# A change to a kernel

A Trainium2 kernel in Tile for eight cores. Each change is traced through the code before it is run; then its result is given, and at the end why.

## The reference

~~~python
import jax, jax.numpy as jnp
from jax import lax
import numpy as np
D_MODEL = 1024
BATCH = 1
SEQ = 256
DEPTH = 2
N_MIXERS = 2
N_HEADS = 16
HEAD_DIM = D_MODEL // N_HEADS
MOBA_BLOCK = 256
MOBA_TOPK = 3
Q_CHUNK = 128
POOL_WINDOWS = (2, 4, 8, 16)
N_POOL_GROUPS = len(POOL_WINDOWS)
POOL_GROUP_DIM = D_MODEL // N_POOL_GROUPS
D_FF = ((8 * D_MODEL // 3 + 127) // 128) * 128
N_ATTN_LAYERS = (DEPTH + N_MIXERS - 1) // N_MIXERS
N_POOL_LAYERS = DEPTH // N_MIXERS
EPS = 1e-6
NEG = -1e30
kernel_name = "hybrid_moba_pool_macaron"
def rmsnorm(x, g):
    xf = x.astype(jnp.float32)
    y = xf * lax.rsqrt(jnp.mean(xf * xf, axis=-1, keepdims=True) + EPS)
    return (y * g.astype(jnp.float32)).astype(x.dtype)
def swiglu(h, w_gate, w_up, w_down):
    return (jax.nn.silu(h @ w_gate) * (h @ w_up)) @ w_down
def alibi_slopes(n_heads):
    return jnp.exp2(-8.0 * jnp.arange(1, n_heads + 1, dtype=jnp.float32) / n_heads)
def moba_attention(h, w_qkv, w_o):
    B, S, D = h.shape
    H, dh, BS = N_HEADS, HEAD_DIM, MOBA_BLOCK
    qkv = h @ w_qkv
    q, k, v = jnp.split(qkv, 3, axis=-1)
    q = q.reshape(B, S, H, dh).astype(jnp.float32) * (dh ** -0.5)
    k = k.reshape(B, S, H, dh).astype(jnp.float32)
    v = v.reshape(B, S, H, dh).astype(jnp.float32)
    nb = -(-S // BS)
    pad = nb * BS - S
    k_pad = jnp.pad(k, ((0, 0), (0, pad), (0, 0), (0, 0)))
    v_pad = jnp.pad(v, ((0, 0), (0, pad), (0, 0), (0, 0)))
    k_blk = k_pad.reshape(B, nb, BS, H, dh).transpose(0, 3, 1, 2, 4)
    v_blk = v_pad.reshape(B, nb, BS, H, dh).transpose(0, 3, 1, 2, 4)
    k_mean = jnp.mean(k_blk, axis=3)
    slopes = alibi_slopes(H)
    n_sel = min(MOBA_TOPK, nb)
    b_ix = jnp.arange(B)[:, None, None, None]
    h_ix = jnp.arange(H)[None, None, :, None]
    def chunk(ci):
        t0 = ci * Q_CHUNK
        qc = lax.dynamic_slice_in_dim(q, t0, Q_CHUNK, axis=1)
        tpos = t0 + jnp.arange(Q_CHUNK, dtype=jnp.int32)
        j = t0 // BS
        gate = jnp.einsum('bchd,bhnd->bchn', qc, k_mean)
        gate = jnp.where(jnp.arange(nb) < j, gate, NEG)
        _, sel = lax.top_k(gate, n_sel)
        valid = jnp.arange(n_sel) < j
        kg = k_blk[b_ix, h_ix, sel]
        vg = v_blk[b_ix, h_ix, sel]
        kpos_sel = sel[..., None] * BS + jnp.arange(BS, dtype=jnp.int32)
        dist_sel = (tpos[None, :, None, None, None] - kpos_sel).astype(jnp.float32)
        s_sel = jnp.einsum('bchd,bchksd->bchks', qc, kg)
        s_sel = s_sel - slopes[None, None, :, None, None] * dist_sel
        s_sel = jnp.where(valid[None, None, None, :, None], s_sel, NEG)
        k_own = lax.dynamic_slice_in_dim(k_pad, j * BS, BS, axis=1)
        v_own = lax.dynamic_slice_in_dim(v_pad, j * BS, BS, axis=1)
        kpos_own = j * BS + jnp.arange(BS, dtype=jnp.int32)
        dist_own = tpos[:, None] - kpos_own[None, :]
        s_own = jnp.einsum('bchd,bshd->bchs', qc, k_own)
        s_own = s_own - slopes[None, None, :, None] * dist_own.astype(jnp.float32)[None, :, None, :]
        s_own = jnp.where((dist_own >= 0)[None, :, None, :], s_own, NEG)
        scores = jnp.concatenate([s_sel.reshape(B, Q_CHUNK, H, n_sel * BS), s_own], axis=-1)
        p = jax.nn.softmax(scores, axis=-1)
        p_sel = p[..., :n_sel * BS].reshape(B, Q_CHUNK, H, n_sel, BS)
        o = (jnp.einsum('bchks,bchksd->bchd', p_sel, vg)
             + jnp.einsum('bchs,bshd->bchd', p[..., n_sel * BS:], v_own))
        return o
    outs = lax.map(chunk, jnp.arange(S // Q_CHUNK, dtype=jnp.int32))
    o = outs.transpose(1, 0, 2, 3, 4).reshape(B, S, D).astype(h.dtype)
    return o @ w_o
def pool_mixer(h, w_pool, scale):
    B, S, D = h.shape
    G = POOL_GROUP_DIM
    hf = h.astype(jnp.float32)
    csum = jnp.concatenate([jnp.zeros((B, 1, D), jnp.float32), lax.cumsum(hf, axis=1)], axis=1)
    t = jnp.arange(S, dtype=jnp.int32)
    groups = []
    for g, w in enumerate(POOL_WINDOWS):
        c = csum[:, :, g * G:(g + 1) * G]
        lo = jnp.maximum(t + 1 - w, 0)
        win_sum = c[:, 1:] - c[:, lo]
        cnt = jnp.minimum(t + 1, w).astype(jnp.float32)
        groups.append(win_sum / cnt[None, :, None] - hf[:, :, g * G:(g + 1) * G])
    y = jnp.stack(groups, axis=2).astype(h.dtype)
    y = jnp.einsum('bsgc,gce->bsge', y, w_pool).reshape(B, S, D)
    return y * scale
def setup_float32(seed: int = 0) -> dict:
    key = jax.random.key(0)
    ks = jax.random.split(key, 11)
    f32 = jnp.float32
    x = jax.random.normal(ks[0], (BATCH, SEQ, D_MODEL), f32)
    ln_gains = 1.0 + 0.02 * jax.random.normal(ks[1], (DEPTH, 3, D_MODEL), f32)
    ffn_w_gate = jax.random.normal(ks[2], (DEPTH, 2, D_MODEL, D_FF), f32) * D_MODEL ** -0.5
    ffn_w_up = jax.random.normal(ks[3], (DEPTH, 2, D_MODEL, D_FF), f32) * D_MODEL ** -0.5
    ffn_w_down = jax.random.normal(ks[4], (DEPTH, 2, D_FF, D_MODEL), f32) * D_FF ** -0.5
    attn_w_qkv = jax.random.normal(ks[5], (N_ATTN_LAYERS, D_MODEL, 3 * D_MODEL), f32) * D_MODEL ** -0.5
    attn_w_o = jax.random.normal(ks[6], (N_ATTN_LAYERS, D_MODEL, D_MODEL), f32) * D_MODEL ** -0.5
    pool_w = jax.random.normal(ks[7], (N_POOL_LAYERS, N_POOL_GROUPS, POOL_GROUP_DIM, POOL_GROUP_DIM), f32) * POOL_GROUP_DIM ** -0.5
    pool_scale = 1.0 + 0.1 * jax.random.normal(ks[8], (N_POOL_LAYERS, D_MODEL), f32)
    final_gain = 1.0 + 0.02 * jax.random.normal(ks[9], (D_MODEL,), f32)
    return {"x": x, "ln_gains": ln_gains, "ffn_w_gate": ffn_w_gate, "ffn_w_up": ffn_w_up,
            "ffn_w_down": ffn_w_down, "attn_w_qkv": attn_w_qkv, "attn_w_o": attn_w_o,
            "pool_w": pool_w, "pool_scale": pool_scale, "final_gain": final_gain}
def reference_float32(x, ln_gains, ffn_w_gate, ffn_w_up, ffn_w_down, attn_w_qkv, attn_w_o, pool_w, pool_scale, final_gain):
    for i in range(DEPTH):
        h = rmsnorm(x, ln_gains[i, 0])
        x = x + 0.5 * swiglu(h, ffn_w_gate[i, 0], ffn_w_up[i, 0], ffn_w_down[i, 0])
        h = rmsnorm(x, ln_gains[i, 1])
        m = i // N_MIXERS
        if i % N_MIXERS == 0:
            x = x + moba_attention(h, attn_w_qkv[m], attn_w_o[m])
        else:
            x = x + pool_mixer(h, pool_w[m], pool_scale[m])
        h = rmsnorm(x, ln_gains[i, 2])
        x = x + 0.5 * swiglu(h, ffn_w_gate[i, 1], ffn_w_up[i, 1], ffn_w_down[i, 1])
    return rmsnorm(x, final_gain)
_drawn_inputs = setup_float32
def setup_float32(seed=0):
    import zlib
    import numpy as np
    out = dict(_drawn_inputs(seed))
    spreads = {}
    factors = {}
    for name, (base, spread) in spreads.items():
        noise = np.random.default_rng([zlib.crc32(name.encode()), seed]).standard_normal(out[name].shape)
        drawn = base * np.exp(spread * noise) if base else spread * noise
        out[name] = __import__('jax').numpy.asarray(drawn.astype(out[name].dtype))
    for name, factor in factors.items():
        out[name] = (out[name] * factor).astype(out[name].dtype)
    return out
def setup_inputs():
    return {k: jnp.asarray(v).astype(jnp.bfloat16) for k, v in setup_float32(0).items()}
def reference(**inputs):
    out = reference_float32(**{k: v.astype(jnp.float32) for k, v in inputs.items()})
    return jax.tree.map(lambda v: v.astype(jnp.bfloat16), out)
~~~

## The kernel

This version passes the check below.

~~~python
import numpy as np
from concourse import mybir
import concourse.bass as bass
AX = ("core_a", "core_b", "hbm")
D, S, DFF, F = 1024, 256, 2816, 352
EPS = 1e-6
BF = mybir.dt.bfloat16
FP = mybir.dt.float32
ACT = mybir.ActivationFunctionType
ALU = mybir.AluOpType
ENG = mybir.EngineType
def input_shard_spec():
    return {
        "x": (None, None, AX),
        "ln_gains": (None, None, AX),
        "ffn_w_gate": (None, None, None, AX),
        "ffn_w_up": (None, None, None, AX),
        "ffn_w_down": (None, None, AX, None),
        "attn_w_o": (None, None, AX),
        "pool_w": (None, ("core_a", "core_b"), None, "hbm"),
        "pool_scale": (None, AX),
        "final_gain": (AX,),
    }
def _alibi_table():
    q = np.arange(128)[:, None]
    k = np.arange(256)[None, :]
    dist = 128 + q - k
    t = np.zeros((8, 128, 2, 256), np.float32)
    for c in range(8):
        for i in range(2):
            slope = np.float32(2.0 ** (-8.0 * (2 * c + i + 1) / 16))
            t[c, :, i, :] = np.where(dist >= 0, -slope * dist.astype(np.float32), np.float32(-1e30))
    return t
def _pool_table(np_bf):
    t = np.arange(128)[:, None]
    tp = np.arange(128)[None, :]
    out = np.zeros((8, 128, 3, 128), np.float32)
    for c in range(8):
        w = (2, 4, 8, 16)[c // 2]
        d = tp - t
        inwin = (d >= 0) & (d < w)
        out[c, :, 0, :] = np.where(inwin, 1.0 / np.minimum(tp + 1, w), 0.0) - (d == 0)
        out[c, :, 1, :] = np.where(inwin, 1.0 / w, 0.0) - (d == 0)
        d2 = d + 128
        out[c, :, 2, :] = np.where((d2 >= 0) & (d2 < w), 1.0 / w, 0.0)
    return out.astype(np_bf)
def kernel(tc, ins, outs):
    nc = tc.nc
    np_bf = mybir.dt.np(BF) if hasattr(mybir.dt, "np") else None
    if np_bf is None:
        import ml_dtypes
        np_bf = ml_dtypes.bfloat16
    ident_np = np.eye(128, dtype=np.float32)
    t_alibi = nc.inline_tensor(_alibi_table(), name="alibi_tab")
    t_pool = nc.inline_tensor(_pool_table(np_bf), name="pool_tab")
    t_idb = nc.inline_tensor(np.concatenate([ident_np, 0.5 * ident_np], 1).astype(np_bf), name="ident_tab")
    t_idf = nc.inline_tensor(ident_np, name="identf_tab")
    out = outs[0]
    with tc.sbuf_pool(name="sb", bufs=1) as sb, tc.psum_pool(name="ps", bufs=1) as ps:
        cnt = [0]
        ROT = dict(snd=3, s=1, pr=2, dgs=2, ptb=2, o=2, sq=2, xg=4, res=4, resg=4, dg=2, rb=4, gs=2, sl=2, s2=2, a=2,
                   ms=4, rc=4, ot=2, sf=2, junk=2, ssrow=4)
        def T(shape, dt, nm):
            cnt[0] += 1
            if nm in ROT:
                return sb.tile(shape, dt, name=f"{nm}_{cnt[0]}", tag=nm, bufs=ROT[nm])
            return sb.tile(shape, dt, name=f"{nm}_{cnt[0]}")
        def P(shape, tag, dt=FP, bufs=1):
            cnt[0] += 1
            return ps.tile(shape, dt, name=f"p{tag}_{cnt[0]}", tag=tag, bufs=bufs)
        pid = nc.sync.partition_id()
        idb = T([128, 256], BF, "idb")
        idf = T([128, 128], FP, "idf")
        ident, halfid = idb[:, 0:128], idb[:, 128:256]
        onesf = T([128, 128], FP, "onesf")
        onesb = T([128, 1], BF, "onesb")
        mhalf = T([128, 1], FP, "mhalf")
        ones1 = T([1, 128], BF, "ones1")
        xin = [T([128, 128], BF, "xin") for _ in range(2)]
        grow = T([8, 128], BF, "grow")
        gfrow = T([1, 128], BF, "gfrow")
        gcol = T([128, 8], FP, "gcol")
        psg = T([128, 1], FP, "psg")
        gfb = T([128, 128], FP, "gfb")
        alibi = T([128, 2, 256], FP, "alibi")
        pmat = T([128, 3, 128], BF, "pmat")
        wg = [T([128, 8, 384], BF, f"wg{f}") for f in range(4)]
        wu = [T([128, 8, 384], BF, f"wu{f}") for f in range(4)]
        wd = [T([128, 3, 1024], BF, f"wd{f}") for f in range(4)]
        wqkv = T([128, 8, 3, 128], BF, "wqkv")
        wo = T([128, 8, 128], BF, "wo")
        wpool = T([128, 2, 128], BF, "wpool")
        RX = [[T([128, 8, 128], BF, f"rx{n}") for _ in range(2)] for n in range(6)]
        RS = [[T([8, 128], BF, f"rs{n}") for _ in range(2)] for n in range(6)]
        RA = [[T([128, 8, 128], BF, f"ra{n}") for _ in range(2)] for n in range(4)]
        RO = [T([128, 8, 128], BF, "ro") for _ in range(2)]
        RF = [T([128, 8, 65], FP, "rf") for _ in range(2)]
        recvs = [t[:] for g in RX + RS + RA for t in g] + [t[:] for t in RO + RF]
        dma = nc.sync.dma_start
        dma(out=xin[0][:], in_=ins["x"][0, 0:128, :])
        nc.scalar.dma_start(out=idb[:], in_=t_idb[:, :])
        dma(out=xin[1][:], in_=ins["x"][0, 128:256, :])
        nc.scalar.dma_start(out=grow[0:6, :], in_=ins["ln_gains"][:, :, :].rearrange("l i f -> (l i) f"))
        nc.scalar.dma_start(out=grow[6:7, :], in_=ins["pool_scale"][:, :])
        nc.scalar.dma_start(out=idf[:], in_=t_idf[:, :])
        def load_ffn(f):
            l, i = f // 2, f % 2
            g = ins["ffn_w_gate"][l, i].rearrange("(k p) f -> p k f", p=128)
            u = ins["ffn_w_up"][l, i].rearrange("(k p) f -> p k f", p=128)
            for q in range(4):
                dma(out=wg[f][:, 2 * q:2 * q + 2, 0:F], in_=g[:, 2 * q:2 * q + 2, :])
                if f == 0:
                    dma(out=wu[f][:, 2 * q:2 * q + 2, 0:F], in_=u[:, 2 * q:2 * q + 2, :])
            if f != 0:
                for q in range(4):
                    dma(out=wu[f][:, 2 * q:2 * q + 2, 0:F], in_=u[:, 2 * q:2 * q + 2, :])
            for kt in range(3):
                n = 128 if kt < 2 else 96
                dma(out=wd[f][0:n, kt, :], in_=ins["ffn_w_down"][l, i, kt * 128:kt * 128 + n, :])
        load_ffn(0)
        wq_src = ins["attn_w_qkv"][0].rearrange("(k p) f -> p k f", p=128)
        for j in range(3):
            for q in range(2):
                dma(out=wqkv[:, 4 * q:4 * q + 4, j, :], in_=wq_src[:, 4 * q:4 * q + 4, bass.ds(pid * 128 + j * 1024, 128)])
        dma(out=alibi[:], in_=t_alibi[bass.ds(pid, 1)].rearrange("o p a b -> (o p) a b"))
        dma(out=wo[:], in_=ins["attn_w_o"][0].rearrange("(k p) f -> p k f", p=128))
        load_ffn(1)
        load_ffn(2)
        dma(out=wpool[:], in_=ins["pool_w"][0, 0].rearrange("(k p) f -> p k f", p=128))
        dma(out=pmat[:], in_=t_pool[bass.ds(pid, 1)].rearrange("o p a b -> (o p) a b"))
        dma(out=gfrow[:], in_=ins["final_gain"][:].unsqueeze(0))
        load_ffn(3)
        nc.vector.memset(onesf[:], 1.0)
        nc.vector.memset(onesb[:], 1.0)
        nc.vector.memset(ones1[:], 1.0)
        nc.vector.memset(mhalf[:], -0.5)
        for f in range(4):
            nc.vector.memset(wg[f][:, :, F:384], 0.0)
            nc.vector.memset(wu[f][:, :, F:384], 0.0)
        pid_pe = nc.tensor.partition_id()
        grp2 = nc.tensor.snap((pid_pe // 2) * 2) if hasattr(nc.tensor, "snap") else (pid_pe // 2) * 2
        groups = [list(range(8))]
        with tc.collective(replica_groups=groups, shared_outs=recvs, sems=36) as cc, \
                tc.manual_schedule(engines={ENG.PE, ENG.Activation, ENG.DVE, ENG.Pool}):
            sem_i = [0]
            def bcast(dst, src, **kw):
                s = cc.sems[sem_i[0]]
                sem_i[0] += 1
                inc = cc.remote_dma_broadcast_einops(dst, src, remote_sem=s, **kw)
                cc.wait_inc(s, inc, acquire=[dst])
            res = [None, None]
            resg = [None, None]
            rcol = [None, None]
            rbc = [None, None]
            def publish(n, h):
                sq = T([128, 128], BF, "sq")
                nc.scalar.activation(out=sq[:], in_=res[h][:], func=ACT.Square)
                p = P([1, 128], "m", bufs=2)
                nc.tensor.matmul(p[:], lhsT=onesb[:], rhs=sq[:], start=True, stop=True)
                row = T([1, 128], BF, "ssrow")
                nc.vector.tensor_copy(out=row[:], in_=p[:])
                bcast(RS[n][h][:], row[:], repeat="R p f -> S (R p) f")
            def new_x(n, h, p, col, addg):
                xg = T([128, 128], BF, "xg")
                nc.vector.scalar_tensor_tensor(out=xg[:], in0=p, scalar=col, in1=addg, op0=ALU.mult, op1=ALU.add)
                bcast(RX[n][h][:], xg[:], repeat="R p f -> S p R f")
            def prep_resg(n, h):
                rg = T([128, 128], FP, "resg")
                nc.vector.tensor_scalar(out=rg[:], in0=res[h][:], scalar1=gcol[:, n:n + 1], scalar2=None, op0=ALU.mult)
                resg[h] = rg
            def start_x(h):
                p = P([128, 128], "s", dt=BF, bufs=2)
                nc.tensor.transpose(p[:], xin[h][:], ident)
                r = T([128, 128], FP, "res")
                xg = T([128, 128], BF, "xg")
                nc.vector.tensor_scalar(out=xg[:], in0=p[:], scalar1=gcol[:, 0:1], scalar2=None, op0=ALU.mult)
                bcast(RX[0][h][:], xg[:], repeat="R p f -> S p R f")
                nc.vector.tensor_copy(out=r[:], in_=p[:])
                res[h] = r
                publish(0, h)
            def rstd_a(n, h):
                p = P([128, 1], "m", bufs=2)
                nc.tensor.matmul(p[:], lhsT=RS[n][h][:], rhs=onesb[0:8, :], start=True, stop=True)
                v = T([128, 1], FP, "ms")
                nc.vector.tensor_scalar(out=v[:], in0=p[:], scalar1=1.0 / D, scalar2=EPS, op0=ALU.mult, op1=ALU.add)
                rc = T([128, 1], FP, "rc")
                nc.gpsimd.tensor_tensor(out=rc[:], in0=v[:], in1=mhalf[:], op=ALU.pow)
                rcol[h] = rc
            def rstd_b(n, h):
                dg = T([128, 128], FP, "dg")
                nc.vector.tensor_scalar(out=dg[:], in0=idf[:], scalar1=rcol[h][:], scalar2=None, op0=ALU.mult)
                p = P([128, 128], "m", bufs=2)
                nc.tensor.matmul(p[:], lhsT=onesf[:], rhs=dg[:], start=True, stop=True)
                rb = T([128, 128], FP, "rb")
                nc.scalar.activation(out=rb[:], in_=p[:], func=ACT.Copy)
                rbc[h] = rb
            def ffn_gu(f, n, h):
                x = RX[n][h]
                G = P([128, 3, 128], "g")
                U = P([128, 3, 128], "u")
                a = T([128, 3, 128], BF, "a")
                def mm(dst, w, m):
                    for k in range(8):
                        nc.tensor.matmul(dst[:, m, :], lhsT=w[:, k, m * 128:(m + 1) * 128], rhs=x[:, k, :], start=k == 0, stop=k == 7)
                mm(G, wg[f], 0)
                rstd_a(n, h)
                yield
                mm(G, wg[f], 1)
                yield
                rstd_b(n, h)
                mm(G, wg[f], 2)
                rb3 = rbc[h][:].unsqueeze(1).to_broadcast([128, 3, 128])
                gs = T([128, 3, 128], BF, "gs")
                nc.vector.tensor_tensor(out=gs[:], in0=G[:], in1=rb3, op=ALU.mult)
                sl = T([128, 3, 128], BF, "sl")
                nc.scalar.activation(out=sl[:], in_=gs[:], func=ACT.Silu)
                s2 = T([128, 3, 128], BF, "s2")
                nc.vector.tensor_tensor(out=s2[:], in0=sl[:], in1=rb3, op=ALU.mult)
                yield
                for m in range(3):
                    mm(U, wu[f], m)
                    nc.vector.tensor_tensor(out=a[:, m, :], in0=U[:, m, :], in1=s2[:, m, :], op=ALU.mult)
                    yield
                yield a
            def ffn_down(f, h, a):
                snd = T([128, 8, 128], BF, "snd")
                for half in range(2):
                    d = P([128, 4, 128], f"d{half}")
                    for jj in range(4):
                        j = half * 4 + jj
                        for kt in range(3):
                            n = 128 if kt < 2 else 96
                            nc.tensor.matmul(d[:, jj, :], lhsT=wd[f][0:n, kt, j * 128:(j + 1) * 128], rhs=a[0:n, kt, :], start=kt == 0, stop=kt == 2)
                    if half == 0:
                        nc.scalar.activation(out=snd[:, 0:4, :], in_=d[:], func=ACT.Copy)
                    else:
                        nc.vector.tensor_copy(out=snd[:, 4:6, :], in_=d[:, 0:2, :])
                        nc.scalar.activation(out=snd[:, 6:8, :], in_=d[:, 2:4, :], func=ACT.Copy)
                bcast(RA[f][h][:], snd[:], rearrange="R P S F -> S P R F")
            def ffn_sum(f, n, h):
                p = P([128, 128], "s", bufs=2)
                for r in range(8):
                    nc.tensor.matmul(p[:], lhsT=halfid, rhs=RA[f][h][:, r, :], start=r == 0, stop=r == 7)
                new_x(n, h, p[:], gcol[:, n:n + 1], resg[h][:])
                r2 = T([128, 128], FP, "res")
                nc.vector.tensor_tensor(out=r2[:], in0=p[:], in1=res[h][:], op=ALU.add)
                res[h] = r2
                publish(n, h)
            kT = T([128, 256], BF, "kT")
            vv = [T([128, 128], BF, "v") for _ in range(2)]
            qT = [T([128, 128], BF, "qT") for _ in range(2)]
            def attn_qkv(n, h):
                x = RX[n][h]
                pq = P([128, 3, 128], "g")
                for j in (0, 1):
                    for k in range(8):
                        nc.tensor.matmul(pq[:, j, :], lhsT=wqkv[:, k, j, :], rhs=x[:, k, :], start=k == 0, stop=k == 7)
                    if j == 0:
                        rstd_a(n, h)
                rstd_b(n, h)
                for k in range(8):
                    nc.tensor.matmul(pq[:, 2, :], lhsT=x[:, k, :], rhs=wqkv[:, k, 2, :], start=k == 0, stop=k == 7)
                nc.vector.tensor_tensor(out=qT[h][:], in0=pq[:, 0, :], in1=rbc[h][:], op=ALU.mult)
                nc.vector.tensor_tensor(out=kT[:, h * 128:(h + 1) * 128], in0=pq[:, 1, :], in1=rbc[h][:], op=ALU.mult)
                nc.scalar.activation(out=vv[h][:], in_=pq[:, 2, :], func=ACT.Copy, scale=rcol[h][:])
            def attn_core(h):
                nk = 128 * (h + 1)
                s = T([128, 2, 256], FP, "s")
                mx = T([128, 2], FP, "mx")
                nmx = T([128, 2], FP, "nmx")
                sm = T([128, 2], FP, "sm")
                rr = T([128, 2], FP, "rr")
                pr = T([128, 2, 256], BF, "pr")
                dgs = T([128, 2, 128], BF, "dgs")
                pss = []
                for i in range(2):
                    p = P([128, 256], "d%d" % i)
                    nc.tensor.matmul(p[:, 0:nk], lhsT=qT[h][64 * i:64 * i + 64, :], rhs=kT[64 * i:64 * i + 64, 0:nk], start=True, stop=True)
                    pss.append(p)
                for i in range(2):
                    nc.vector.scalar_tensor_tensor(out=s[:, i, 0:nk], in0=pss[i][:, 0:nk], scalar=0.125, in1=alibi[:, i, 256 - nk:256], op0=ALU.mult, op1=ALU.add)
                    nc.vector.tensor_reduce(out=mx[:, i:i + 1], in_=s[:, i, 0:nk], axis=mybir.AxisListType.X, op=ALU.max)
                    nc.vector.tensor_scalar(out=nmx[:, i:i + 1], in0=mx[:, i:i + 1], scalar1=-1.0, scalar2=None, op0=ALU.mult)
                    nc.scalar.activation(out=pr[:, i, 0:nk], in_=s[:, i, 0:nk], func=ACT.Exp, bias=nmx[:, i:i + 1], accum_out=sm[:, i:i + 1])
                for i in range(2):
                    nc.vector.reciprocal(out=rr[:, i:i + 1], in_=sm[:, i:i + 1])
                    nc.vector.tensor_scalar(out=dgs[:, i, :], in0=ident, scalar1=rr[:, i:i + 1], scalar2=None, op0=ALU.mult)
                pt = P([128, 4, 128], "u")
                ptb = T([128, 4, 128], BF, "ptb")
                po = P([128, 128], "s", bufs=2)
                for i in range(2):
                    for b in range(h + 1):
                        nc.tensor.matmul(pt[:, 2 * i + b, :], lhsT=pr[:, i, b * 128:(b + 1) * 128], rhs=dgs[:, i, :], start=True, stop=True)
                    nc.vector.tensor_copy(out=ptb[:, 2 * i:2 * i + h + 1, :], in_=pt[:, 2 * i:2 * i + h + 1, :])
                for i in range(2):
                    for b in range(h + 1):
                        nc.tensor.matmul(po[64 * i:64 * i + 64, :], lhsT=vv[b][:, 64 * i:64 * i + 64], rhs=ptb[:, 2 * i + b, :], start=b == 0, stop=b == h)
                ot = T([128, 128], BF, "ot")
                nc.vector.tensor_copy(out=ot[:], in_=po[:])
                bcast(RO[h][:], ot[:], repeat="R p f -> S p R f")
            def attn_out(n, h):
                p = P([128, 128], "s", bufs=2)
                for k in range(8):
                    nc.tensor.matmul(p[:], lhsT=wo[:, k, :], rhs=RO[h][:, k, :], start=k == 0, stop=k == 7)
                new_x(n, h, p[:], gcol[:, n:n + 1], resg[h][:])
                r2 = T([128, 128], FP, "res")
                nc.vector.tensor_tensor(out=r2[:], in0=p[:], in1=res[h][:], op=ALU.add)
                res[h] = r2
                publish(n, h)
            zz = [T([128, 128], BF, "z") for _ in range(2)]
            def pool_mix(n, h):
                x = RX[n][h]
                p = P([128, 128], "s", bufs=2)
                for k in range(2):
                    nc.tensor.matmul(p[:], lhsT=x[:, bass.ds(grp2 + k, 1), :].rearrange("p o f -> p (o f)"), rhs=wpool[:, k, :], start=k == 0, stop=k == 1)
                rstd_a(n, h)
                nc.scalar.activation(out=zz[h][:], in_=p[:], func=ACT.Copy, scale=rcol[h][:])
                p2 = P([128, 128], "s", bufs=2)
                nc.tensor.matmul(p2[:], lhsT=zz[h][:], rhs=pmat[:, h, :], start=True, stop=h == 0)
                if h:
                    nc.tensor.matmul(p2[:], lhsT=zz[0][:], rhs=pmat[:, 2, :], start=False, stop=True)
                new_x(n + 1, h, p2[:], psg[:], resg[h][:])
                r2 = T([128, 128], FP, "res")
                nc.vector.scalar_tensor_tensor(out=r2[:], in0=p2[:], scalar=gcol[:, 6:7], in1=res[h][:], op0=ALU.mult, op1=ALU.add)
                res[h] = r2
                publish(n + 1, h)
            def last_down(f, h, a):
                snd = T([128, 8, 128], BF, "snd")
                for half in range(2):
                    d = P([128, 4, 128], f"d{half}")
                    for kt in range(3):
                        n = 128 if kt < 2 else 96
                        nc.tensor.matmul(d[:].rearrange("p a b -> p (a b)"), lhsT=a[0:n, kt, :], rhs=wd[f][0:n, kt, half * 512:half * 512 + 512], start=kt == 0, stop=kt == 2)
                    nc.scalar.activation(out=snd[:, 4 * half:4 * half + 2, :], in_=d[:, 0:2, :], func=ACT.Copy)
                    nc.vector.tensor_copy(out=snd[:, 4 * half + 2:4 * half + 4, :], in_=d[:, 2:4, :])
                bcast(RA[f][h][:], snd[:], rearrange="R P S F -> S P R F")
            def last_sum(f, h):
                p = P([128, 128], "s", bufs=2)
                nc.tensor.matmul(p[:], lhsT=res[h][:], rhs=idf[:], start=True, stop=False)
                for r in range(8):
                    nc.tensor.matmul(p[:], lhsT=halfid, rhs=RA[f][h][:, r, :], start=False, stop=r == 7)
                sf = T([128, 65], FP, "sf")
                junk = T([128, 128], BF, "junk")
                nc.vector.tensor_tensor(out=sf[:, 0:64].bitcast(BF), in0=p[:], in1=gfb[:], op=ALU.mult)
                nc.scalar.activation(out=junk[:], in_=p[:], func=ACT.Square, accum_out=sf[:, 64:65])
                bcast(RF[h][:], sf[:], repeat="R p f -> S p R f")
            def last_norm(h):
                ms = T([128, 1], FP, "ms")
                v = T([128, 1], FP, "ms")
                rc = T([128, 1], FP, "rc")
                o = T([128, 1024], BF, "o")
                ss = RF[h][:, :, 64:65].rearrange("p r o -> p (r o)")
                xb = RF[h][:].rearrange("p r f -> p (r f)").bitcast(BF).rearrange("p (r f) -> p r f", r=8)
                nc.vector.tensor_reduce(out=ms[:], in_=ss, axis=mybir.AxisListType.X, op=ALU.add)
                nc.vector.tensor_scalar(out=v[:], in0=ms[:], scalar1=1.0 / D, scalar2=EPS, op0=ALU.mult, op1=ALU.add)
                nc.gpsimd.tensor_tensor(out=rc[:], in0=v[:], in1=mhalf[:], op=ALU.pow)
                ov = o[:].rearrange("p (r f) -> p r f", r=8)
                nc.vector.tensor_scalar(out=ov[:, 0:5], in0=xb[:, 0:5, 0:128], scalar1=rc[:], scalar2=None, op0=ALU.mult)
                nc.scalar.activation(out=ov[:, 5:8], in_=xb[:, 5:8, 0:128], func=ACT.Copy, scale=rc[:])
                dma(out=out[0, h * 128:(h + 1) * 128, :], in_=o[:])
            pt = P([128, 8], "m", dt=BF, bufs=2)
            nc.tensor.transpose(pt[:, 0:7], grow[0:7, :], ident[0:7, 0:7])
            nc.vector.tensor_copy(out=gcol[:, 0:7], in_=pt[:, 0:7])
            start_x(0)
            start_x(1)
            nc.vector.tensor_tensor(out=psg[:], in0=gcol[:, 6:7], in1=gcol[:, 5:6], op=ALU.mult)
            def run_ffn(f, n, prev_tail, last=False, b_pre=None):
                pass
            def drive(g, steps):
                r = None
                for _ in range(steps):
                    r = next(g)
                return r
            def ffn_pair(f, n, nn, mid_a=None, last=False):
                prep_resg(nn, 0) if not last else None
                g = ffn_gu(f, n, 0)
                drive(g, 5)
                if mid_a:
                    mid_a()
                drive(g, 1)
                a = drive(g, 1)
                (last_down if last else ffn_down)(f, 0, a)
                prep_resg(nn, 1) if not last else None
                g = ffn_gu(f, n, 1)
                drive(g, 5)
                if last:
                    last_sum(f, 0)
                else:
                    ffn_sum(f, nn, 0)
                drive(g, 1)
                a = drive(g, 1)
                (last_down if last else ffn_down)(f, 1, a)
            ffn_pair(0, 0, 1)
            prep_resg(2, 0)
            attn_qkv(1, 0)
            ffn_sum(0, 1, 1)
            prep_resg(2, 1)
            attn_core(0)
            attn_qkv(1, 1)
            attn_out(2, 0)
            attn_core(1)
            ffn_pair(1, 2, 3, mid_a=lambda: attn_out(2, 1))
            ffn_pair(2, 3, 4, mid_a=lambda: ffn_sum(1, 3, 1))
            prep_resg(5, 0)
            pool_mix(4, 0)
            ffn_sum(2, 4, 1)
            prep_resg(5, 1)
            pg = P([128, 128], "m", bufs=2)
            nc.tensor.matmul(pg[:], lhsT=ones1[:], rhs=gfrow[:], start=True, stop=True)
            nc.scalar.activation(out=gfb[:], in_=pg[:], func=ACT.Copy)
            ffn_pair(3, 5, None, mid_a=lambda: pool_mix(4, 1), last=True)
            last_norm(0)
            last_sum(3, 1)
            last_norm(1)
~~~

## The check

Each version is built for the chip and then run in the instruction-level simulator with its race detector on. The run must end, and the outputs must be finite and agree with the reference within bounds. A version can fail by a data race, a semaphore race, a deadlock, NaN or inf, wrong values, a read of memory that it has not written, or a refusal by the build. The simulator fills memory that was never written with NaN and refuses most reads of bytes that still belong to an earlier tile. Tile gives a tile its slot at its first write; tiles of one tag take their slots in the order in which the code first writes them, while other ready work may be reordered; a deadlock over slots is found when the kernel is built.

## Change 1, to the kernel above

~~~diff
--- before.py
+++ after.py
@@ -29,7 +29,7 @@
     for c in range(8):
         for i in range(2):
             slope = np.float32(2.0 ** (-8.0 * (2 * c + i + 1) / 16))
-            t[c, :, i, :] = np.where(dist >= 0, -slope * dist.astype(np.float32), np.float32(-1e30))
+            t[c, :, i, :] = np.where(dist >= 0, -8 * slope * dist.astype(np.float32), np.float32(-8e30))
     return t
 def _pool_table(np_bf):
     t = np.arange(128)[:, None]
@@ -77,10 +77,13 @@
         mhalf = T([128, 1], FP, "mhalf")
         ones1 = T([1, 128], BF, "ones1")
         xin = [T([128, 128], BF, "xin") for _ in range(2)]
-        grow = T([8, 128], BF, "grow")
+        grow = T([6, 128], BF, "grow")
+        prow = T([1, 128], BF, "prow")
+        warm = T([128, 1], FP, "warm")
         gfrow = T([1, 128], BF, "gfrow")
         gcol = T([128, 8], FP, "gcol")
         psg = T([128, 1], FP, "psg")
+        pscol = T([128, 1], FP, "pscol")
         gfb = T([128, 128], FP, "gfb")
         alibi = T([128, 2, 256], FP, "alibi")
         pmat = T([128, 3, 128], BF, "pmat")
@@ -96,13 +99,13 @@
         RO = [T([128, 8, 128], BF, "ro") for _ in range(2)]
         RF = [T([128, 8, 65], FP, "rf") for _ in range(2)]
         recvs = [t[:] for g in RX + RS + RA for t in g] + [t[:] for t in RO + RF]
+        nc.vector.memset(mhalf[:], -0.5)
         dma = nc.sync.dma_start
         dma(out=xin[0][:], in_=ins["x"][0, 0:128, :])
         nc.scalar.dma_start(out=idb[:], in_=t_idb[:, :])
+        dma(out=grow[:], in_=ins["ln_gains"][:, :, :].rearrange("l i f -> (l i) f"))
         dma(out=xin[1][:], in_=ins["x"][0, 128:256, :])
-        nc.scalar.dma_start(out=grow[0:6, :], in_=ins["ln_gains"][:, :, :].rearrange("l i f -> (l i) f"))
-        nc.scalar.dma_start(out=grow[6:7, :], in_=ins["pool_scale"][:, :])
-        nc.scalar.dma_start(out=idf[:], in_=t_idf[:, :])
+        nc.scalar.activation(out=warm[:], in_=mhalf[:], func=ACT.Silu)
         def load_ffn(f):
             l, i = f // 2, f % 2
             g = ins["ffn_w_gate"][l, i].rearrange("(k p) f -> p k f", p=128)
@@ -125,18 +128,19 @@
         dma(out=alibi[:], in_=t_alibi[bass.ds(pid, 1)].rearrange("o p a b -> (o p) a b"))
         dma(out=wo[:], in_=ins["attn_w_o"][0].rearrange("(k p) f -> p k f", p=128))
         load_ffn(1)
+        dma(out=prow[:], in_=ins["pool_scale"][:, :])
         load_ffn(2)
         dma(out=wpool[:], in_=ins["pool_w"][0, 0].rearrange("(k p) f -> p k f", p=128))
         dma(out=pmat[:], in_=t_pool[bass.ds(pid, 1)].rearrange("o p a b -> (o p) a b"))
         dma(out=gfrow[:], in_=ins["final_gain"][:].unsqueeze(0))
         load_ffn(3)
+        nc.vector.memset(onesb[:], 1.0)
         nc.vector.memset(onesf[:], 1.0)
-        nc.vector.memset(onesb[:], 1.0)
         nc.vector.memset(ones1[:], 1.0)
-        nc.vector.memset(mhalf[:], -0.5)
         for f in range(4):
-            nc.vector.memset(wg[f][:, :, F:384], 0.0)
-            nc.vector.memset(wu[f][:, :, F:384], 0.0)
+            (nc.vector if f == 0 else nc.gpsimd).memset(wg[f][:, :, F:384], 0.0)
+            (nc.vector if f == 0 else nc.gpsimd).memset(wu[f][:, :, F:384], 0.0)
+        nc.vector.tensor_copy(out=idf[:], in_=ident)
         pid_pe = nc.tensor.partition_id()
         grp2 = nc.tensor.snap((pid_pe // 2) * 2) if hasattr(nc.tensor, "snap") else (pid_pe // 2) * 2
         groups = [list(range(8))]
@@ -196,41 +200,51 @@
                 rbc[h] = rb
             def ffn_gu(f, n, h):
                 x = RX[n][h]
-                G = P([128, 3, 128], "g")
-                U = P([128, 3, 128], "u")
+                G = P([128, 2, 128], "g")
+                G2 = P([128, 4, 128], "d0")
+                U = P([128, 2, 128], "u")
+                U2 = P([128, 4, 128], "d1")
                 a = T([128, 3, 128], BF, "a")
+                gs = T([128, 3, 128], BF, "gs")
+                sl = T([128, 3, 128], BF, "sl")
+                s2 = T([128, 3, 128], BF, "s2")
                 def mm(dst, w, m):
                     for k in range(8):
-                        nc.tensor.matmul(dst[:, m, :], lhsT=w[:, k, m * 128:(m + 1) * 128], rhs=x[:, k, :], start=k == 0, stop=k == 7)
-                mm(G, wg[f], 0)
-                rstd_a(n, h)
-                yield
-                mm(G, wg[f], 1)
+                        nc.tensor.matmul(dst, lhsT=w[:, k, m * 128:(m + 1) * 128], rhs=x[:, k, :], start=k == 0, stop=k == 7)
+                def gate(src, lo, hi):
+                    rb = rbc[h][:].unsqueeze(1).to_broadcast([128, hi - lo, 128])
+                    nc.vector.tensor_tensor(out=gs[:, lo:hi, :], in0=src, in1=rb, op=ALU.mult)
+                    nc.scalar.activation(out=sl[:, lo:hi, :], in_=gs[:, lo:hi, :], func=ACT.Silu)
+                    nc.vector.tensor_tensor(out=s2[:, lo:hi, :], in0=sl[:, lo:hi, :], in1=rb, op=ALU.mult)
+                mm(G[:, 0, :], wg[f], 0)
                 yield
                 rstd_b(n, h)
-                mm(G, wg[f], 2)
-                rb3 = rbc[h][:].unsqueeze(1).to_broadcast([128, 3, 128])
-                gs = T([128, 3, 128], BF, "gs")
-                nc.vector.tensor_tensor(out=gs[:], in0=G[:], in1=rb3, op=ALU.mult)
-                sl = T([128, 3, 128], BF, "sl")
-                nc.scalar.activation(out=sl[:], in_=gs[:], func=ACT.Silu)
-                s2 = T([128, 3, 128], BF, "s2")
-                nc.vector.tensor_tensor(out=s2[:], in0=sl[:], in1=rb3, op=ALU.mult)
+                mm(G[:, 1, :], wg[f], 1)
                 yield
-                for m in range(3):
-                    mm(U, wu[f], m)
-                    nc.vector.tensor_tensor(out=a[:, m, :], in0=U[:, m, :], in1=s2[:, m, :], op=ALU.mult)
-                    yield
+                gate(G[:], 0, 2)
+                mm(G2[:, 0, :], wg[f], 2)
+                yield
+                gate(G2[:, 0:1, :], 2, 3)
+                mm(U[:, 0, :], wu[f], 0)
+                yield
+                mm(U[:, 1, :], wu[f], 1)
+                nc.vector.tensor_tensor(out=a[:, 0:2, :], in0=U[:], in1=s2[:, 0:2, :], op=ALU.mult)
+                yield
+                mm(U2[:, 0, :], wu[f], 2)
+                nc.vector.tensor_tensor(out=a[:, 2, :], in0=U2[:, 0, :], in1=s2[:, 2, :], op=ALU.mult)
                 yield a
-            def ffn_down(f, h, a):
+            def ffn_down(f, h, a, between=None):
                 snd = T([128, 8, 128], BF, "snd")
                 for half in range(2):
                     d = P([128, 4, 128], f"d{half}")
-                    for jj in range(4):
-                        j = half * 4 + jj
-                        for kt in range(3):
-                            n = 128 if kt < 2 else 96
-                            nc.tensor.matmul(d[:, jj, :], lhsT=wd[f][0:n, kt, j * 128:(j + 1) * 128], rhs=a[0:n, kt, :], start=kt == 0, stop=kt == 2)
+                    for kts in ((0, 1), (2,)):
+                        for jj in range(4):
+                            j = half * 4 + jj
+                            for kt in kts:
+                                n = 128 if kt < 2 else 96
+                                nc.tensor.matmul(d[:, jj, :], lhsT=wd[f][0:n, kt, j * 128:(j + 1) * 128], rhs=a[0:n, kt, :], start=kt == 0, stop=kt == 2, skip_group_check=True)
+                        if half == 1 and kts == (0, 1) and between:
+                            between()
                     if half == 0:
                         nc.scalar.activation(out=snd[:, 0:4, :], in_=d[:], func=ACT.Copy)
                     else:
@@ -256,8 +270,7 @@
                     for k in range(8):
                         nc.tensor.matmul(pq[:, j, :], lhsT=wqkv[:, k, j, :], rhs=x[:, k, :], start=k == 0, stop=k == 7)
                     if j == 0:
-                        rstd_a(n, h)
-                rstd_b(n, h)
+                        rstd_b(n, h)
                 for k in range(8):
                     nc.tensor.matmul(pq[:, 2, :], lhsT=x[:, k, :], rhs=wqkv[:, k, 2, :], start=k == 0, stop=k == 7)
                 nc.vector.tensor_tensor(out=qT[h][:], in0=pq[:, 0, :], in1=rbc[h][:], op=ALU.mult)
@@ -266,7 +279,6 @@
             def attn_core(h):
                 nk = 128 * (h + 1)
                 s = T([128, 2, 256], FP, "s")
-                mx = T([128, 2], FP, "mx")
                 nmx = T([128, 2], FP, "nmx")
                 sm = T([128, 2], FP, "sm")
                 rr = T([128, 2], FP, "rr")
@@ -278,10 +290,8 @@
                     nc.tensor.matmul(p[:, 0:nk], lhsT=qT[h][64 * i:64 * i + 64, :], rhs=kT[64 * i:64 * i + 64, 0:nk], start=True, stop=True)
                     pss.append(p)
                 for i in range(2):
-                    nc.vector.scalar_tensor_tensor(out=s[:, i, 0:nk], in0=pss[i][:, 0:nk], scalar=0.125, in1=alibi[:, i, 256 - nk:256], op0=ALU.mult, op1=ALU.add)
-                    nc.vector.tensor_reduce(out=mx[:, i:i + 1], in_=s[:, i, 0:nk], axis=mybir.AxisListType.X, op=ALU.max)
-                    nc.vector.tensor_scalar(out=nmx[:, i:i + 1], in0=mx[:, i:i + 1], scalar1=-1.0, scalar2=None, op0=ALU.mult)
-                    nc.scalar.activation(out=pr[:, i, 0:nk], in_=s[:, i, 0:nk], func=ACT.Exp, bias=nmx[:, i:i + 1], accum_out=sm[:, i:i + 1])
+                    nc.vector.tensor_tensor_reduce(out=s[:, i, 0:nk], in0=pss[i][:, 0:nk], in1=alibi[:, i, 256 - nk:256], scale=-0.125, scalar=3.0e38, op0=ALU.add, op1=ALU.min, accum_out=nmx[:, i:i + 1])
+                    nc.scalar.activation(out=pr[:, i, 0:nk], in_=s[:, i, 0:nk], func=ACT.Exp, bias=nmx[:, i:i + 1], scale=-1.0, accum_out=sm[:, i:i + 1])
                 for i in range(2):
                     nc.vector.reciprocal(out=rr[:, i:i + 1], in_=sm[:, i:i + 1])
                     nc.vector.tensor_scalar(out=dgs[:, i, :], in0=ident, scalar1=rr[:, i:i + 1], scalar2=None, op0=ALU.mult)
@@ -313,7 +323,6 @@
                 p = P([128, 128], "s", bufs=2)
                 for k in range(2):
                     nc.tensor.matmul(p[:], lhsT=x[:, bass.ds(grp2 + k, 1), :].rearrange("p o f -> p (o f)"), rhs=wpool[:, k, :], start=k == 0, stop=k == 1)
-                rstd_a(n, h)
                 nc.scalar.activation(out=zz[h][:], in_=p[:], func=ACT.Copy, scale=rcol[h][:])
                 p2 = P([128, 128], "s", bufs=2)
                 nc.tensor.matmul(p2[:], lhsT=zz[h][:], rhs=pmat[:, h, :], start=True, stop=h == 0)
@@ -321,7 +330,7 @@
                     nc.tensor.matmul(p2[:], lhsT=zz[0][:], rhs=pmat[:, 2, :], start=False, stop=True)
                 new_x(n + 1, h, p2[:], psg[:], resg[h][:])
                 r2 = T([128, 128], FP, "res")
-                nc.vector.scalar_tensor_tensor(out=r2[:], in0=p2[:], scalar=gcol[:, 6:7], in1=res[h][:], op0=ALU.mult, op1=ALU.add)
+                nc.vector.scalar_tensor_tensor(out=r2[:], in0=p2[:], scalar=pscol[:], in1=res[h][:], op0=ALU.mult, op1=ALU.add)
                 res[h] = r2
                 publish(n + 1, h)
             def last_down(f, h, a):
@@ -359,56 +368,66 @@
                 nc.scalar.activation(out=ov[:, 5:8], in_=xb[:, 5:8, 0:128], func=ACT.Copy, scale=rc[:])
                 dma(out=out[0, h * 128:(h + 1) * 128, :], in_=o[:])
             pt = P([128, 8], "m", dt=BF, bufs=2)
-            nc.tensor.transpose(pt[:, 0:7], grow[0:7, :], ident[0:7, 0:7])
-            nc.vector.tensor_copy(out=gcol[:, 0:7], in_=pt[:, 0:7])
+            nc.tensor.transpose(pt[:, 0:6], grow[:], ident[0:6, 0:6])
+            nc.vector.tensor_copy(out=gcol[:, 0:6], in_=pt[:, 0:6])
             start_x(0)
             start_x(1)
-            nc.vector.tensor_tensor(out=psg[:], in0=gcol[:, 6:7], in1=gcol[:, 5:6], op=ALU.mult)
-            def run_ffn(f, n, prev_tail, last=False, b_pre=None):
-                pass
+            rstd_a(0, 0)
             def drive(g, steps):
                 r = None
                 for _ in range(steps):
                     r = next(g)
                 return r
-            def ffn_pair(f, n, nn, mid_a=None, last=False):
-                prep_resg(nn, 0) if not last else None
-                g = ffn_gu(f, n, 0)
-                drive(g, 5)
-                if mid_a:
-                    mid_a()
-                drive(g, 1)
-                a = drive(g, 1)
-                (last_down if last else ffn_down)(f, 0, a)
-                prep_resg(nn, 1) if not last else None
-                g = ffn_gu(f, n, 1)
-                drive(g, 5)
-                if last:
-                    last_sum(f, 0)
-                else:
-                    ffn_sum(f, nn, 0)
-                drive(g, 1)
-                a = drive(g, 1)
-                (last_down if last else ffn_down)(f, 1, a)
-            ffn_pair(0, 0, 1)
+            def gu(f, n, h, at=None):
+                g = ffn_gu(f, n, h)
+                for i in range(6):
+                    a = next(g)
+                    if at and i in at:
+                        at[i]()
+                return a
+            prep_resg(1, 0)
+            prep_resg(1, 1)
+            a = gu(0, 0, 0)
+            ffn_down(0, 0, a, between=lambda: rstd_a(0, 1))
+            a = gu(0, 0, 1, {3: lambda: ffn_sum(0, 1, 0)})
+            ffn_down(0, 1, a, between=lambda: rstd_a(1, 0))
             prep_resg(2, 0)
+            nc.scalar.activation(out=warm[:], in_=mhalf[:], func=ACT.Exp)
             attn_qkv(1, 0)
+            attn_core(0)
             ffn_sum(0, 1, 1)
             prep_resg(2, 1)
-            attn_core(0)
+            rstd_a(1, 1)
             attn_qkv(1, 1)
             attn_out(2, 0)
             attn_core(1)
-            ffn_pair(1, 2, 3, mid_a=lambda: attn_out(2, 1))
-            ffn_pair(2, 3, 4, mid_a=lambda: ffn_sum(1, 3, 1))
-            prep_resg(5, 0)
+            nc.scalar.activation(out=warm[:], in_=mhalf[:], func=ACT.Silu)
+            rstd_a(2, 0)
+            prep_resg(3, 0)
+            a = gu(1, 2, 0, {3: lambda: (attn_out(2, 1), prep_resg(3, 1))})
+            ffn_down(1, 0, a, between=lambda: rstd_a(2, 1))
+            a = gu(1, 2, 1, {3: lambda: (ffn_sum(1, 3, 0), prep_resg(4, 0))})
+            ffn_down(1, 1, a, between=lambda: rstd_a(3, 0))
+            a = gu(2, 3, 0, {3: lambda: (ffn_sum(1, 3, 1), prep_resg(4, 1))})
+            ffn_down(2, 0, a, between=lambda: rstd_a(3, 1))
+            pt = P([128, 2], "m", dt=BF, bufs=2)
+            nc.tensor.transpose(pt[:, 0:1], prow[:], ident[0:1, 0:1])
+            nc.vector.tensor_copy(out=pscol[:], in_=pt[:, 0:1])
+            nc.vector.tensor_tensor(out=psg[:], in0=pscol[:], in1=gcol[:, 5:6], op=ALU.mult)
+            pg = P([128, 128], "m", bufs=2)
+            nc.tensor.matmul(pg[:], lhsT=ones1[:], rhs=gfrow[:], start=True, stop=True)
+            nc.scalar.activation(out=gfb[:], in_=pg[:], func=ACT.Copy)
+            a = gu(2, 3, 1, {3: lambda: (ffn_sum(2, 4, 0), prep_resg(5, 0))})
+            ffn_down(2, 1, a, between=lambda: rstd_a(4, 0))
             pool_mix(4, 0)
             ffn_sum(2, 4, 1)
             prep_resg(5, 1)
-            pg = P([128, 128], "m", bufs=2)
-            nc.tensor.matmul(pg[:], lhsT=ones1[:], rhs=gfrow[:], start=True, stop=True)
-            nc.scalar.activation(out=gfb[:], in_=pg[:], func=ACT.Copy)
-            ffn_pair(3, 5, None, mid_a=lambda: pool_mix(4, 1), last=True)
+            rstd_a(5, 0)
+            a = gu(3, 5, 0, {2: lambda: rstd_a(4, 1), 3: lambda: pool_mix(4, 1)})
+            last_down(3, 0, a)
+            rstd_a(5, 1)
+            a = gu(3, 5, 1, {3: lambda: last_sum(3, 0)})
+            last_down(3, 1, a)
             last_norm(0)
             last_sum(3, 1)
             last_norm(1)
~~~

### Trace

1. The hunks in order.
- `_alibi_table`: scaled by 8, mask -8e30.
- Tiles: `grow` is [6,128]; `prow`, `warm`, `pscol` are new.
- Loads: `mhalf` memset moved up, gains on the sync queue, the `idf` load dropped, Silu warm-up on ACT.
- `prow` load added after `load_ffn(1)`; pad memsets for f 1..3 on Pool; `idf` copied from `ident`.
- `ffn_gu`: PSUM tags g, d0, u, d1; six yields; `rstd_a` removed.
- `ffn_down`: kt passes split, `skip_group_check=True`, `between` hook.
- `attn_qkv`: `rstd_a` removed, `rstd_b` moved after j=0.
- `attn_core`: `tensor_tensor_reduce` replaces three Vector instructions; Exp gets scale -1.
- `pool_mix`: `rstd_a` removed, `pscol` used.
- Driver: 6-column transpose, new call order with hooks.

2. Alibi and the fused reduce. Does the sign work out? `scale=-0.125` with `op0=ALU.add` gives s = -0.125·(qk + 8·bias) = -(0.125·qk + bias), if the scale applies to the op0 result. With `op1=ALU.min` from 3.0e38, nmx = -max(score). Exp computes exp(-s + nmx) = exp(score - max). The mask becomes +1e30, so exp gives 0. Only `pss[i]` is in PSUM; alibi is in SBUF, which the one-PSUM-input limit for Vector permits. The argument semantics are not printed, but they fit this algebra. Nothing fails in the printed algebra.

3. New names. `prow` is written by DMA before its transpose; that transpose fills `pt[:, 0:1]` of a two-column tile. An odd count zeroes the paired half-word, which belongs to this tile and is never read. `pscol` is copied from it, then `psg` is computed, both ahead of `pool_mix(4, 0)`. `gcol` column 6 is no longer read. `mhalf` is written before the first `warm`. `idf` is a bf16 copy of 0 and 1, which is exact. The pads F:384 on Pool are disjoint from the DMA range 0:F. All closed.

4. `ffn_gu` banks. Tags g, u, d0, d1 take one bank each, m and s two each: eight banks. G holds m=0 and m=1 in one bank; each chain of eight matmuls finishes before the next starts, so a later start clears only bits and G's first data stays. G2 takes d0 after that tag's previous tile, U2 takes d1 likewise. In `ffn_down`, d0 needs G2 read by `gate(G2[:, 0:1, :], 2, 3)`, issued earlier, and d1 needs U2 read by the product into `a[:, 2, :]`, also earlier. The i=3 hooks use tags s and m only. No slot cycle.

5. Does each moved `rstd_a` find its row published?
- (0,0) and (0,1): `start_x` publishes both.
- (1,0), in `ffn_down(0, 1)`: published by the hook in `gu(0, 0, 1)`.
- (1,1): follows `ffn_sum(0, 1, 1)`.
- (2,0) follows `attn_out(2, 0)`; (2,1) follows `attn_out(2, 1)`.
- (3,0), (3,1) and (4,0) follow the hooks that call `ffn_sum`.
- (5,0) follows `pool_mix(4, 0)`. (4,1) is hook 2 of `gu(3, 5, 0)`, before `pool_mix(4, 1)` in hook 3; (5,1) follows that.
- `rcol[0]` for (5,0) is not overwritten by (4,1), which sets `rcol[1]`.
Every wait is on something issued earlier, and `rc` and `ms` rotate over four. Closed.

6. `resg`. `prep_resg(5, 0)` comes after `ffn_sum(2, 4, 0)` has consumed the n=4 value, and before `pool_mix(4, 0)` needs the n=5 value. `prep_resg(4, 0)` follows `ffn_sum(1, 3, 0)`. `attn_core(0)` before `ffn_sum(0, 1, 1)` reads only `kT[:, 0:128]` and `vv[0]`. Closed.

7. Semaphores: 4 in `start_x`, 8 down sends, 12 in six `ffn_sum`, 2 in `attn_core`, 4 in `attn_out`, 4 in `pool_mix`, 2 in `last_sum`. Total 36, matching `sems=36`.

8. `ffn_down` by hand. Tile `d` is [128,4,128] fp32, 2048 bytes, exactly one bank. The loops are `for kts in ((0, 1), (2,))` outside and `for jj in range(4)` inside, with `start=kt == 0`. Do the four groups stay open together in one bank?
- jj=0: kt 0 starts, kt 1 adds. Columns 0..127 hold w0+w1 with bits set.
- jj=1: kt 0 has start. The Trainium skill's PSUM page says a first matmul clears the has_written bits of the whole 2 KiB bank on each quadrant it writes. The output spans 128 partitions, hence all four quadrants. The bits of columns 0..127 are now clear, the data still there.
- jj=2 clears jj=1's bits; jj=3 clears jj=2's. After the first pass only columns 384..511 have bits set.
- Second pass, kt=2, `start=False`: jj=0 finds clear bits and overwrites, leaving w2 alone. jj=1 and jj=2 do the same. jj=3 finds bits set and adds correctly.

9. Is anything restoring the bits? The second pass sets bits only on its own columns and has no start. The hook `rstd_a` writes tag m, another bank. TensorE writes land in issue order, so this result is the same on every schedule. The page states that this mistake raises no error, and `skip_group_check=True` appears to turn off the group check, so a refusal is not expected.

10. Size of the error. For jj 0, 1, 2 in each half, six of eight destination cores receive only the kt=2 part: 96 of 352 rows of this core's share, on every core alike. About 73% of the FFN sum is lost for six of eight column groups, in FFNs 0, 1 and 2. `last_down` still runs one group per bank and is right. The values stay finite, since w2 is finite and the downstream norms, softmax and matmuls keep them so.

11. `attn_qkv` has `rstd_b` between j=0 and j=1; it writes tag m while `pq` is in g, and each j group is complete before the next. Closed. SBUF growth is a few hundred bytes.

12. Weighing: slots, waits, semaphore counts and new operands close, with the fused reduce's argument semantics resting on an unprinted definition. The interleaved groups in `ffn_down` are certain on every schedule and corrupt three FFN outputs by a large share. The forecast is finite outputs that miss the reference.

Verdict before the run: it gives wrong values (chance of passing: 4 in 100).

### Result

The version gave wrong values.

~~~text
AssertionError: relative error 3.606269e-01 > 2e-2
assert 0.36062694896412845 < 0.02
~~~

## Trying a fix

Step 8 found it: `start=kt == 0` for each `jj` clears the bits of the groups still open in `d`, and the relative error 0.3606 against 0.02 fits that loss. A repair needs one start per bank, before all four groups, leaving the kt split.

~~~diff
--- before.py
+++ after.py
@@ -243,5 +243,5 @@
                             for kt in kts:
                                 n = 128 if kt < 2 else 96
-                                nc.tensor.matmul(d[:, jj, :], lhsT=wd[f][0:n, kt, j * 128:(j + 1) * 128], rhs=a[0:n, kt, :], start=kt == 0, stop=kt == 2, skip_group_check=True)
+                                nc.tensor.matmul(d[:, jj, :], lhsT=wd[f][0:n, kt, j * 128:(j + 1) * 128], rhs=a[0:n, kt, :], start=kt == 0 and jj == 0, stop=kt == 2, skip_group_check=True)
                         if half == 1 and kts == (0, 1) and between:
                             between()
~~~

The matmul with `jj == 0`, `kt == 0` clears the whole bank's bits in all four quadrants. The first write of each later `jj` finds clear bits and overwrites; every `kt` 1 and 2 finds set bits and adds. Queue order keeps this sequence, and counts and space stay unchanged. The remaining risk is a fault the loss hid, chiefly the scale order of `tensor_tensor_reduce`, or the treatment of groups without their own start. A pass is likely. Chance of passing: 88 in 100.

The patched version passed the check.

The run confirms that one start per bank cures the fault: each column group now adds all three `kt` parts. The kt split, the `between` hook and the order of the matmuls stay, so nothing is given up and no order is added. `skip_group_check=True` stood in the failing version too, so no check is newly quieted. The code shows no other place to mend. The patched version was not run on a chip.

## Why change 1 failed

The deciding rule is in the Trainium skill's PSUM page: a first matmul clears the has_written bits of the whole 2 KiB bank on the quadrants it writes, and leaves the data. A later matmul without the flag then overwrites where it should add.

The kernel before the change used the same start flag but kept `kt` innermost, so each group ended before the next one cleared its bits.

The page reports this loss on trn2 with no error raised. A chip run of the failing version would be wrong too (not run).

The trace in hindsight. The forecast of wrong values was right, by the right cause. Steps 8 and 9 decided it and hold: the first runs the pass order through the bank's bits, the second shows that nothing restores them. Step 2 rested on unprinted semantics of `tensor_tensor_reduce`, and step 9 guessed at `skip_group_check=True`. The failing version ran through to the comparison with the reference, which settles the guess about a refusal. The patched version keeps the fused reduce and the new call order and passes, so within the check's bounds those doubts close as well.

To carry over. When a change interleaves matmul accumulation groups within one PSUM bank and quadrant, track the has_written bits after each start flag. On trn2, while such groups are open together, either only the first matmul issued there carries it and the groups use disjoint columns, or VectorE first sets the region to 0.0 and no matmul carries it.
